# A change to a kernel

A Trainium2 kernel in Tile. Each change is traced through the code before it is run; then its result is given, and at the end why.

## The inputs

From the reference program:

~~~python
D_MODEL = 1024
BATCH = 1
SEQ = 1024
DEPTH = 1
DEC_BATCH = 1
DEC_SEQ = 64
PAST_LEN = 1024
CHUNK = 64
N_PREV_CHUNKS = 8
BAND_PAST = N_PREV_CHUNKS * CHUNK
BAND = BAND_PAST + CHUNK
HEAD_DIM = 64
H_A = 8
H_B = 8
WIDTH_A = H_A * HEAD_DIM
WIDTH_B = H_B * HEAD_DIM
MIX_WIDTH = WIDTH_A + WIDTH_B
IN_COLS = 3 * WIDTH_A + 3 * WIDTH_B + H_B
REL_CLIP = 128
Q_BLOCK = 128
N_MEM = 256
H_M = 4
HEAD_DIM_M = D_MODEL // H_M
D_FF = 2816
CONV_W = 3
EPS = 1e-6
kernel_name = "hybrid_chunk_band_fox_stream_step"
_drawn_inputs = setup_inputs
def setup_inputs(seed: int = 0) -> dict:
    key = jax.random.key(seed)
    ks = jax.random.split(key, 32)
    f32 = jnp.float32
    L = DEPTH
    la = min(BAND_PAST, PAST_LEN)
    def nrm(k, shape, scale=1.0):
        return jax.random.normal(k, shape, f32) * scale
    def gain(k, shape):
        return 1.0 + 0.1 * nrm(k, shape)
    return {
        'x_prompt': nrm(ks[0], (BATCH, SEQ, D_MODEL)),
        'x_sample': nrm(ks[1], (DEC_BATCH, DEC_SEQ, D_MODEL)),
        'cache_a_k': nrm(ks[2], (L, DEC_BATCH, la, H_A, HEAD_DIM)),
        'cache_a_v': nrm(ks[3], (L, DEC_BATCH, la, H_A, HEAD_DIM)),
        'cache_b_k': nrm(ks[4], (L, DEC_BATCH, PAST_LEN, H_B, HEAD_DIM)),
        'cache_b_v': nrm(ks[5], (L, DEC_BATCH, PAST_LEN, H_B, HEAD_DIM)),
        'cache_b_logf': jax.nn.log_sigmoid(3.0 + nrm(ks[6], (L, DEC_BATCH, PAST_LEN, H_B))),
        'cache_mem_k': nrm(ks[7], (L, DEC_BATCH, N_MEM, H_M, HEAD_DIM_M)),
        'cache_mem_v': nrm(ks[8], (L, DEC_BATCH, N_MEM, H_M, HEAD_DIM_M)),
        'state_conv': nrm(ks[9], (L, DEC_BATCH, CONV_W - 1, D_FF)),
        'mem_prompt': nrm(ks[10], (BATCH, N_MEM, D_MODEL)),
        'w_in': nrm(ks[11], (L, D_MODEL, IN_COLS), D_MODEL ** -0.5),
        'b_f': 3.0 + 0.1 * nrm(ks[12], (L, H_B)),
        'g_qa': gain(ks[13], (L, HEAD_DIM)),
        'g_ka': gain(ks[14], (L, HEAD_DIM)),
        'rel_bias': nrm(ks[15], (L, H_A, 2 * REL_CLIP + 1), 0.1),
        'g_qb': gain(ks[16], (L, HEAD_DIM)),
        'g_kb': gain(ks[17], (L, HEAD_DIM)),
        'w_o': nrm(ks[18], (L, MIX_WIDTH, D_MODEL), MIX_WIDTH ** -0.5),
        'g_norm1': gain(ks[19], (L, D_MODEL)),
        'g_norm2': gain(ks[20], (L, D_MODEL)),
        'g_mem': gain(ks[21], (L, D_MODEL)),
        'w_mq': nrm(ks[22], (L, D_MODEL, D_MODEL), D_MODEL ** -0.5),
        'w_mkv': nrm(ks[23], (L, D_MODEL, 2 * D_MODEL), D_MODEL ** -0.5),
        'g_mq': gain(ks[24], (L, HEAD_DIM_M)),
        'g_mk': gain(ks[25], (L, HEAD_DIM_M)),
        'w_mo': nrm(ks[26], (L, D_MODEL, D_MODEL), D_MODEL ** -0.5),
        'g_norm3': gain(ks[27], (L, D_MODEL)),
        'w_up': nrm(ks[28], (L, D_MODEL, 2 * D_FF), D_MODEL ** -0.5),
        'w_conv': nrm(ks[29], (L, CONV_W, D_FF), CONV_W ** -0.5),
        'b_conv': nrm(ks[30], (L, D_FF), 0.02),
        'w_down': nrm(ks[31], (L, D_FF, D_MODEL), D_FF ** -0.5),
    }
def setup_inputs(seed=0):
    import zlib
    import numpy as np
    out = dict(_drawn_inputs(seed))
    spreads = {}
    factors = {'cache_b_logf': 2.864,
     'g_qa': 7.228,
     'rel_bias': 8.0,
     'g_norm2': 4.99,
     'g_mq': 4.36,
     'b_conv': 5.477}
    for name, (base, spread) in spreads.items():
        noise = np.random.default_rng([zlib.crc32(name.encode()), seed]).standard_normal(out[name].shape)
        drawn = base * np.exp(spread * noise) if base else spread * noise
        out[name] = __import__('jax').numpy.asarray(drawn.astype(out[name].dtype))
    for name, factor in factors.items():
        out[name] = (out[name] * factor).astype(out[name].dtype)
    return out
~~~

## The kernel

This version passes the check below. Parts that the changes do not touch are left out, as marked.

~~~python
from contextlib import ExitStack
import concourse.bass as bass
import concourse.tile as tile
from concourse import mybir
from concourse._compat import with_exitstack
F32 = mybir.dt.float32
F32R = mybir.dt.float32r
ACT = mybir.ActivationFunctionType
ALU = mybir.AluOpType
AX = mybir.AxisListType
PSUM = bass.MemoryType.PSUM
DRAM = bass.MemoryType.DRAM
P = 128
T = 1024
S = 64
N = T + S
D = 1024
KT = 8
NT = T // P
NF = 22
PAIRS = (0, 1, 2, 3, 4, 5, 6, 7)
SAMPLES = (4, 7, 5, 6, 0, 1, 3, 2)
SLOW = 7
LEFT = (0, 0, 0, 15)
PER = (4, 8, 9, 12, 6, 5, 6, 0, 0)
STAGE, MIXES = 4, 8
EPS = 1e-6
NEG = -1e30
# ... lines 29 to 34 stand in the diff
    act, dve, pool, pe = nc.scalar, nc.vector, nc.gpsimd, nc.tensor
    def f32(ap):
        return ap.bitcast(F32)
    act.preload_act_table_set("natural_log_exp_and_others")
    const = ctx.enter_context(tc.tile_pool(name="const", bufs=1, side="left"))
    dram = ctx.enter_context(tc.tile_pool(name="dram", bufs=1, space=DRAM))
# ... lines 41 to 44 left out
    gcol = const.tile([P, 4, KT], F32, name="gcol")
# ... lines 46 to 57 left out
    def rsq(pl, ms, out, n, rows=P):
# ... lines 59 to 61 left out
        act.activation(y, y, ACT.Exp, scale=-0.5)
        dve.tensor_tensor(a, ms, y, op=ALU.mult)
        dve.scalar_tensor_tensor(a, a, -0.5, y, op0=ALU.mult, op1=ALU.mult)
        dve.scalar_tensor_tensor(out, a, 1.5, y, op0=ALU.add, op1=ALU.mult)
    small = ctx.enter_context(tc.tile_pool(name="small", bufs=1, side="left"))
# ... lines 67 to 69 left out
    flog = small.tile([P, 9, 8], F32, name="flog")
    ctok = small.tile([P, NT, 8], F32, name="ctok")
    stok = small.tile([P, 4], F32, name="stok")
    msum, rmem, emem = (small.tile([P, 2], F32, name=x) for x in ("msum", "rmem", "emem"))
# ... lines 74 to 80 stand in the diff
    def bank(tag):
        return ps.tile([P, 512], F32, name=tag, bufs=1 if tag in ("tq", "O") else 2)
    left = ExitStack()
    xp = left.enter_context(tc.tile_pool(name="xp", bufs=1, side="left"))
    wp = left.enter_context(tc.tile_pool(name="wp", bufs=1, side="left"))
    x2 = [xp.tile([P, KT, T], F32R, name=f"x{n}") for n in ("hi", "lo")]
    xs = xp.tile([P, KT, 2, S], F32R, name="xs")
    def load_w(p, k):
        nw = 392 if p == 0 else 384
        raw = wp.tile([P, 392], F32, name="wraw", bufs=4)
        nc.sync.dma_start(raw[:, :nw], i["w0"][k] if p == 0 else i["w1"][p - 1, k])
        return raw
    def split_w(p, k, raw):
        nw = 392 if p == 0 else 384
        hi = wp.tile([P, 392], F32R, name="whi", bufs=12)
        lo = wp.tile([P, 392], F32R, name="wlo", bufs=12)
# ... lines 97 to 111 left out
        dve.tensor_scalar(msum, msum, EPS, None, op0=ALU.add)
        rsq(wk, msum, rmem, 2)
        dve.tensor_scalar(emem, msum, EPS, None, op0=ALU.mult)
# ... lines 115 to 119 left out
    def stats_end(t0, t1):
        ms = wk.tile([P, 9], F32, name="ms1", bufs=2)
# ... lines 122 to 128 left out
            raw = f32(wk.tile([P, 4, 2, P], F32R, name=("pth", "ptl")[z], bufs=2)).rearrange("p k a t -> p k (a t)")
# ... lines 130 to 134 left out
        dst = [xs[:, k, a] for a in range(2)] if c == 4 else [a[:, k, c * 256:(c + 1) * 256] for a in x2]
        split_x(*dst, raw[:, k % 4], k)
    def columns(c, z, raw=None):
        raw = raw or load_x(c, z)
# ... lines 139 to 148 left out
        raw = wa.tile([P, T], F32, name="bias", bufs=2)[:, :784].rearrange("p (k c) -> p k c", k=2)
# ... lines 150 to 167 left out
        def __init__(self):
            self.kh = wa.tile([P, 2, 256], F32R, name="kh", bufs=5)
            self.kl = wa.tile([P, 2, 256], F32R, name="kl", bufs=5)
            self.v = wa.tile([P, 2, 2, 2, 64], F32R, name="v", bufs=5)
            self.q = wa.tile([P, 2, 256], F32R, name="q", bufs=2)
    groups = {}
    def squares(src, rows):
        sq = wk.tile([P, 256], F32, name="sq", bufs=2)
# ... lines 176 to 193 left out
    def gained(hi, lo, src, g, rows=slice(0, P)):
        act.activation(hi, src, ACT.Copy, scale=g)
        dve.scalar_tensor_tensor(lo, src[rows], g[rows], f32(hi[rows]), op0=ALU.mult, op1=ALU.subtract)
# ... lines 197 to 207 left out
    def place(main, subs):
        for n, f in enumerate(main):
            f()
            for at, g in subs:
                if at == n:
                    g()
# ... lines 214 to 223 left out
        raw = wa.tile([P, 256], F32, name="qkraw", bufs=2)
        act.copy(raw, pj[:, 0:256])
        sq = squares(pj[:, 0:256], P)
# ... lines 227 to 262 left out
        sq = squares(sm[:, 0:256], S)
# ... lines 264 to 286 left out
        act.activation(z, z, ACT.Exp, scale=-1.0)
# ... lines 288 to 299 left out
        for c0 in range(0, 9, 4):
# ... lines 301 to 308 left out
        for n, dst in ((T, negc), (N, negs)):
# ... lines 310 to 344 left out
    mixes = {}
    class Attn:
        def __init__(self, p, g, h):
            self.p, self.g, self.h = p, g, h
            self.lo = max(0, 2 * g - 4) if p < 4 else 0
# ... lines 350 to 369 left out
            sp = ps.tile([P, 2, 512], F32, name="S", bufs=1).rearrange("p a b -> p (a b)")
# ... lines 371 to 403 left out
                hi = wk.tile([P, 4, 2, P], F32R, name="pth", bufs=2)
                lo = wk.tile([P, 4, 2, P], F32R, name="ptl", bufs=2)
# ... lines 406 to 442 left out
    todo, late, turns, ends, extra, held = [], [], [], [], [], []
    def substeps(slow=False):
        sc = todo[0].scores() if todo else []
# ... lines 446 to 449 left out
        first = held[:]
# ... lines 451 to 486 left out
        subs = substeps()
# ... lines 488 to 495 left out
    left = ExitStack()
    mp = left.enter_context(tc.tile_pool(name="mp", bufs=1, side="left"))
    kmd = dram.tile([4, 2, P, 256], F32, name="kmd")
    vmd = dram.tile([2, P, T], F32, name="vmd")
    mem = [mp.tile([P, KT, 256], F32R, name=f"m{n}") for n in ("hi", "lo")]
# ... lines 501 to 503 left out
        raw = wk.tile([P, N], F32, name="s", bufs=4)[:, :1024].rearrange("p (k t) -> p k t", k=4)
# ... lines 505 to 508 left out
        raw = mp.tile([P, 4, 256], F32, name="mwraw", bufs=2)
# ... lines 510 to 512 left out
        raw = wraw[n, y // 2][:, 2 * (y % 2):2 * (y % 2) + 2]
        hi = mp.tile([P, 2, 256], F32R, name="mwhi", bufs=6)
        lo = mp.tile([P, 2, 256], F32R, name="mwlo", bufs=6)
# ... lines 516 to 532 left out
        rows_ = slice(t * P, (t + 1) * P)
# ... lines 534 to 537 left out
            sq = wk.tile([P, 256], F32, name="sq", bufs=2)
# ... lines 539 to 556 left out
    class Sample:
        def __init__(self, p):
            self.p = p
            self.ctx = 512 if p < 4 else T
            self.nc = self.ctx // 512
            self.ck, self.cv = (i["cak"], i["cav"]) if p < 4 else (i["cbk"], i["cbv"])
# ... lines 563 to 624 left out
            sp = ps.tile([P, 2, 512], F32, name="S", bufs=1)
# ... lines 626 to 650 left out
            hi = wk.tile([P, 4, 2, P], F32R, name="pth", bufs=2)[:, :, c % 2]
            lo = wk.tile([P, 4, 2, P], F32R, name="ptl", bufs=2)[:, :, c % 2]
# ... lines 653 to 657 left out
        def sum(self, c):
            last = c == self.nc
            if c == 0:
                self.op = ps.tile([P, 2, P], F32, name="O", bufs=1).rearrange("p a b -> p (a b)")
            rows_, n = (S, 1) if last else (P, 4)
# ... lines 663 to 668 left out
                t = wk.tile([P, 64], F32, name="st", bufs=2)
# ... lines 670 to 674 left out
        def out(self):
            tq = bank("PT").rearrange("p (a b) -> p a b", a=4)
# ... lines 677 to 680 left out
    line = []
# ... lines 682 to 710 left out
    assert not (todo or late or turns or ends)
    heads.close()
    rest = ExitStack()
    mq = rest.enter_context(tc.tile_pool(name="mq", bufs=1, side="right"))
    smix = mq.tile([P, 8, S], F32, name="smix")
# ... lines 716 to 725 stand in the diff
        def fetch(self):
            while len(self.raws) < 3 and self.n + len(self.raws) < len(srcs):
                raw = self.pl.tile([P, 4, P], F32, name="raw", bufs=3)
                nc.sync.dma_start(raw, srcs[self.n + len(self.raws)])
                self.raws.append(raw)
        def upto(self, n):
            while self.n < min(n, len(srcs)):
                raw = self.raws.pop(0)
# ... lines 734 to 748 stand in the diff
                pe.matmul(out()[:, :cn], w[a][:, k % 4], x[b][k][:, c0:c0 + cn], start=k == 0 and n == 0, stop=k == KT - 1 and n == 2)
            if end and k % 4 == 3:
                stream.done(j + k // 4)
        return [lambda k=k: piece(k) for k in range(KT)]
# ... lines 753 to 759 stand in the diff
            return self.t
    mixr = []
    first = [Product(2 * m, mixr, c, c == 2) for m, c in ((0, 0), (0, 1))]
    def parts(pl, name):
        return [[pl.tile([P, N + 4], F32R, name=f"{name}{x}{k}")[:, :N] for k in range(KT)] for x in range(2)]
# ... lines 765 to 774 stand in the diff
        raws = {}
        def load_mix(k):
            raws[k] = stage.tile([P, T], F32, name="mraw", bufs=STAGE)
            nc.sync.dma_start(raws[k], mixd[k])
        def split_mix(k):
            act.copy(mixr[0][k][:, 0:T], raws[k])
            dve.tensor_tensor(mixr[1][k][:, 0:T], raws[k], f32(mixr[0][k][:, 0:T]), op=ALU.subtract)
# ... lines 782 to 787 left out
        return ha, [lambda k=k: split_load(k) for k in range(KT)], x
    old, mixes_todo, ha = [], [], None
    todo = first[:]
    for x in range(len(samples) + 1):
        if not line and ha is None:
            ha, mixes_todo, early_x = open_left()
        cur = samples[x] if x < len(samples) else None
        nxt = samples[x + 1] if x + 1 < len(samples) else None
# ... lines 796 to 802 left out
        subs = new[:1] + old[:1] + new[1:2] + old[1:2] + new[2:3] + old[2:-1] + new[3:] + fin[:1] + old[-1:] + fin[1:]
# ... lines 804 to 817 left out
    for k in range(KT):
        act.copy(mixr[0][k][:, T:N], smix[:, k])
        dve.tensor_tensor(mixr[1][k][:, T:N], smix[:, k], f32(mixr[0][k][:, T:N]), op=ALU.subtract)
    rest.close()
    right.close()
    x1d = dram.tile([8, P, N], F32, name="x1d")
    xd = dram.tile([8, P, N], F32, name="x2d")
    hb = ctx.enter_context(tc.tile_pool(name="hb", bufs=1, side="right"))
# ... lines 826 to 838 stand in the diff
        r = deferred[:]
        deferred.clear()
        return r
    def project(j, x, order, firsts, res, out, nxt, gi, accs, after):
        acc = [row(tag) for tag in accs]
        for n, (m, c) in enumerate(order):
            c0, cn = CHUNKS[c]
            xr = row("qhi", 768)
            xr, xo = xr[:, 0:cn], xr[:, 384:384 + cn]
            if firsts and n == 0:
                xr = early_x
            else:
                nc.sync.dma_start(xr, res[m, :, c0:c0 + cn])
            if n < len(firsts):
                g = firsts[n]
            else:
                g = Product(j + 2 * m, x, c, c == 2, "PT" if firsts and n < 4 else "pj")
            yield g
            g = g.t[:, :cn]
            dve.tensor_tensor(xo, g, xr, op=ALU.add)
            nc.sync.dma_start(out[m, :, c0:c0 + cn], xo)
            hi, lo = (nxt[z][m][:, c0:c0 + cn] for z in range(2))
            act.activation(hi, xo, ACT.Copy, scale=gcol[:, gi, m:m + 1])
            dve.scalar_tensor_tensor(lo, xo, gcol[:, gi, m:m + 1], f32(hi), op0=ALU.mult, op1=ALU.subtract)
            if m == 0:
                act.activation(acc[c][:, :cn], xo, ACT.Square, scale=1.0 / 32)
            else:
                sq = row("qlo", cn)
                act.activation(sq, xo, ACT.Square, scale=1.0 / 32)
                pool.tensor_tensor(acc[c][:, :cn], acc[c][:, :cn], sq, op=ALU.add)
            if m == KT - 1:
                deferred.append((4, lambda c=c: after(c, acc[c])))
# ... lines 871 to 877 stand in the diff
        for t in range(3):
            rows = min(P, cn - t * P)
            pe.matmul(st[:rows, t], acc[:, t * P:t * P + rows], ones[:, 0:2], start=True, stop=True)
            dve.tensor_scalar(e2[:rows, 3 * c + t:3 * c + t + 1], st[:rows, t, 0:1], EPS, EPS, op0=ALU.add, op1=ALU.mult)
    for n, g in enumerate(project(0, mixr, ORDER, first, i["xT"], x1d, h2, 1, ("kSh", "kSl", "vSh"), after_o)):
        if n > 1 or g in todo:
            place(g.pieces, take())
# ... lines 885 to 891 stand in the diff
            return (kmd if what[1] == "P" else i["cmk"])[h].rearrange("d p t -> p d t")
        return (vmd if what[1] == "P" else i["cmv"])[:, :, h * 256:(h + 1) * 256].rearrange("b p d -> p b d")
    def load_kv(h, what):
        kvraw[h, what] = f32(tmp("kvraw", [P, 2, 256]))
        nc.sync.dma_start(kvraw[h, what], kv_src(h, what))
    def split_kv(h, what):
        raw = kvraw.pop((h, what))
        kv[h, what] = [tmp(what + x, [P, 2, 256]) for x in "hl"]
        act.copy(kv[h, what][0], raw)
        pool.tensor_tensor(kv[h, what][1], raw, f32(kv[h, what][0]), op=ALU.subtract)
    class Mem:
        def __init__(self, h, c):
            self.h, self.c = h, c
            self.c0, self.cn = CHUNKS[c]
            self.rows = [min(P, self.cn - t * P) for t in range(3)]
            self.parts = [(0, 384, "P")] if c < 2 else [(0, 256, "P"), (256, 320, "S")]
        def query(self):
# ... lines 909 to 912 left out
            for d in range(2):
                g = Product(16 + 4 * h + 2 * d, h2, self.c, self.c == 2)
                def end(d=d, g=g):
# ... lines 916 to 924 left out
        def norm(self):
            st = bank("PT").rearrange("p (t z) -> p t z", z=2)
            ms = pl.tile([P, 3], F32, name="ms", bufs=2)
# ... lines 928 to 939 left out
                self.sp = ps.tile([P, 2, 512], F32, name="S", bufs=1)
# ... lines 941 to 962 left out
        def turn(self, t):
# ... lines 964 to 969 left out
            if t == 2:
                for b in range(2):
                    act.copy(self.p2[0][:, b, :cn], self.pts[b][:, :cn])
                    dve.tensor_tensor(self.p2[1][:, b, :cn], self.pts[b][:, :cn], f32(self.p2[0][:, b, :cn]), op=ALU.subtract)
        def value(self, d):
            op = bank(("O", "tq")[d])
            for a0, a1, which in self.parts:
                v = kv[self.h, "v" + which]
                n = 0
                for b in range(2):
# ... lines 980 to 988 stand in the diff
            r += [(0, lambda: v.value(0)), (1, lambda: v.value(1))]
        if u:
            r += [(2, lambda: u.score(0)), (4, lambda: u.score(1)), (5, u.norm), (6, lambda: u.score(2)),
                  (8, lambda: u.soft(0)), (8, lambda: u.soft(1)), (9, lambda: u.soft(2)),
                  (11, lambda: u.turn(0)), (12, lambda: u.turn(1)), (13, lambda: u.turn(2))]
        return r
    mems = [Mem(h, c) for h in range(4) for c in range(3)]
    KINDS = ("kP", "vP", "kS", "vS")
# ... lines 997 to 999 left out
    for n, u in enumerate(mems):
        h, c = u.h, u.c
        a, b = (mems[n - 1] if n else None), (mems[n - 2] if n > 1 else None)
        subs = attending(a, b) + take()
        def move(h, what):
            split_kv(h, what)
            x = kinds.index((h, what)) + 2
            if x < len(kinds):
                load_kv(*kinds[x])
        if c == 0:
            subs.append((8, lambda: move(h, "kP")))
        elif c == 1:
            subs += [(5, lambda: move(h, "vP")), (14, lambda: move(h, "kS"))]
# ... lines 1013 to 1087 stand in the diff
            for j in range(1, 3):
# ... lines 1089 to 1132 stand in the diff
def in_order(tc):
    last = {}
    for ins in list(tc.nc.cur_bb.bb.instructions):
        engine = str(ins.engine).split(".")[-1]
        if ins.outs and engine in last:
            out = getattr(ins.outs[0], "bass_ap", None)
            if out is not None and f"{engine} {out.tensor.name.rpartition('_')[0]}" in ORDERED:
                tc.add_manual_dep(ins, last[engine], mybir.DependencyInfo(
                    mybir.DependencyClass.NoSync, mybir.DependencyReason.DATA), reason="order")
        last[engine] = ins.name
# ... lines 1143 to 1146 left out
def _pack(x):
# ... lines 1148 to 1152 left out
    parts = []
# ... lines 1154 to 1186 left out
    cv = r["conv"].transpose(1, 0, 2).reshape(2816, 4).T
# ... lines 1188 to 1199 left out
    return tuple(np.ascontiguousarray(v) for v in out)
# ... lines 1201 to 1211 left out
    for name, shape in _OUTS.items():
# ... lines 1213 to 1217 left out
~~~

## The check

Each version is built for the chip and then run in the instruction-level simulator with its race detector on. The run must end, and the outputs must be finite and agree with the reference within bounds. A version can fail by a data race, a semaphore race, a deadlock, NaN or inf, wrong values, a read of memory that it has not written, or a refusal by the build. The simulator fills memory that was never written with NaN and refuses most reads of bytes that still belong to an earlier tile. Tile gives a tile its slot at its first write; tiles of one tag take their slots in the order in which the code first writes them, while other ready work may be reordered; a deadlock over slots is found when the kernel is built.

## Change 1, to the kernel above

~~~diff
--- before.py
+++ after.py
@@ -29,6 +29,9 @@
 BIG = 3e38
 SPLIT = ((0, 0), (0, 1), (1, 0))
 CHUNKS = ((0, 384), (384, 384), (768, 320))
+H, Q = N // 2, N // 4
+ROWS = (0, 4, 1, 5, 2, 6, 3, 7)
+NG = NF // 2
 @with_exitstack
 def hybrid_step(ctx: ExitStack, tc: tile.TileContext, i: dict, o: dict):
     nc = tc.nc
@@ -74,7 +77,8 @@
     dve.memset(flog, 0.0)
     dve.memset(ssq, 1.0)
     right = ExitStack()
-    ps = ctx.enter_context(tc.tile_pool(name="ps", bufs=1, space=PSUM))
+    banks = ExitStack()
+    ps = banks.enter_context(tc.tile_pool(name="ps", bufs=1, space=PSUM))
     wk = right.enter_context(tc.tile_pool(name="wk", bufs=1, side="right"))
     heads = ExitStack()
     wa = heads.enter_context(tc.tile_pool(name="wa", bufs=1, side="right"))
@@ -716,10 +720,9 @@
     samples = [Sample(p) for p in SAMPLES]
     samples[0].load()
     step(0, [samples[0].prep, lambda: samples[0].splitk(0)])
-    late_left = ExitStack()
+    late_left, mixes = ExitStack(), ExitStack()
     stream = None
-    srcs = [i[n][m][:, 4 * c:4 * c + 4] for n, nm in (("w_o", 8), ("w_mq", 8), ("w_mo", 8)) for m in range(nm) for c in range(2)]
-    srcs += [i["w_up"][m][:, 4 * c:4 * c + 4] for f in range(NF) for m in (f, NF + f) for c in range(2)]
+    srcs = [i[n][m][:, 4 * c:4 * c + 4] for n, ms in (("w_o", range(8)), ("w_mq", range(8)), ("w_mo", ROWS), ("w_mo", ROWS)) for m in ms for c in range(2)]
     class Stream:
         def __init__(self, pl):
             self.pl, self.raws, self.tiles, self.n = pl, [], {}, 0
@@ -734,15 +737,15 @@
                 hi = self.pl.tile([P, 4, P], F32R, name="hi", bufs=4)
                 lo = self.pl.tile([P, 4, P], F32R, name="lo", bufs=4)
                 act.copy(hi, raw)
-                pool.tensor_tensor(lo, raw, f32(hi), op=ALU.subtract)
+                (dve if self.n >= 48 else pool).tensor_tensor(lo, raw, f32(hi), op=ALU.subtract)
                 self.tiles[self.n] = hi, lo
                 self.n += 1
                 self.fetch()
         def done(self, j):
             self.tiles.pop(j)
             self.upto(j + 5)
-    def gemm(out, j, x, c, end):
-        c0, cn = CHUNKS[c]
+    def gemm(out, j, x, chunk, end):
+        c0, cn = chunk
         def piece(k):
             w = stream.tiles[j + k // 4]
             for n, (a, b) in enumerate(SPLIT):
@@ -753,7 +756,7 @@
     class Product:
         def __init__(self, j, x, c, end, tag="pj"):
             self.tag, self.t = tag, None
-            self.pieces = gemm(self.out, j, x, c, end)
+            self.pieces = gemm(self.out, j, x, CHUNKS[c] if isinstance(c, int) else c, end)
         def out(self):
             if self.t is None:
                 self.t = bank(self.tag)
@@ -765,10 +768,10 @@
     def open_left():
         nonlocal stream
         left.close()
-        ha = late_left.enter_context(tc.tile_pool(name="ha", bufs=1, side="left"))
         stream = Stream(late_left.enter_context(tc.tile_pool(name="wr", bufs=1, side="left")))
         x = late_left.enter_context(tc.tile_pool(name="x0", bufs=1, side="left")).tile([P, 384], F32, name="x0")
         nc.sync.dma_start(x, i["xT"][0, :, 0:384])
+        ha = mixes.enter_context(tc.tile_pool(name="ha", bufs=1, side="left"))
         stage = rest.enter_context(tc.tile_pool(name="stage", bufs=1, side="left"))
         mixr.extend(parts(ha, "a"))
         stream.fetch()
@@ -826,13 +829,15 @@
     pl = ctx.enter_context(tc.tile_pool(name="pl", bufs=1, side="right"))
     ones = hb.tile([P, P], F32, name="ones")
     dve.memset(ones, 1.0)
-    def wide():
-        return [[t[:, k] for k in range(KT)] for t in (hb.tile([P, KT, N], F32R, name=x) for x in ("hhi", "hlo"))]
+    queries = ExitStack()
+    hq = queries.enter_context(tc.tile_pool(name="hq", bufs=1, side="right"))
     BUFS = {"qhi": 2, "qlo": 2, "kvraw": 2, "s": 3}
     def tmp(tag, shape):
+        if tag in ("vSh", "vSl"):
+            return pl.tile([P, 2, Q], F32R, name=tag)[:, :, :shape[2]]
         return pl.tile(shape, F32R, name=tag, bufs=BUFS.get(tag, 1))
     def row(tag, n=384):
-        shape = [P, 2, 384] if tag in ("qhi", "qlo") else [P, 2, 256]
+        shape = [P, 2, 384] if tag in ("qhi", "qlo", "sq", "pth", "ptl") else [P, 2, Q if tag in ("vSh", "vSl") else 256]
         return f32(tmp(tag, shape)).rearrange("p a b -> p (a b)")[:, :n]
     deferred = []
     def take():
@@ -871,7 +876,7 @@
     ORDER = [(0, 0), (0, 1), (1, 0), (0, 2), (1, 1), (1, 2)] + [(m, c) for m in range(2, 8) for c in range(3)]
     e2 = hb.tile([P, 9], F32, name="e2")
     dve.memset(e2, 1.0)
-    h2 = wide()
+    h2 = [[t[:, k] for k in range(KT)] for t in (hq.tile([P, KT, N], F32R, name=x) for x in ("hhi", "hlo"))]
     def after_o(c, acc):
         c0, cn = CHUNKS[c]
         st = bank("PT").rearrange("p (t z) -> p t z", z=2)
@@ -885,7 +890,14 @@
     gq = hb.tile([P, 2], F32, name="gq")
     nc.sync.dma_start(gq, i["g_mq"])
     dve.tensor_scalar(gq, gq, 1.0 / 16, None, op0=ALU.mult)
-    oT = parts(ha, "a")
+    mixes.close()
+    halves_ = ExitStack()
+    fp = late_left.enter_context(tc.tile_pool(name="fp", bufs=1, side="left", reuse_waits="tile"))
+    gp_ = halves_.enter_context(tc.tile_pool(name="gp", bufs=1, side="left", reuse_waits="tile"))
+    def half_row(n, dt=F32R):
+        return fp.tile([P, H], dt, name=f"f{n}")[:, :H]
+    oT = [[[half_row(8 * p + k) if z == 0 else gp_.tile([P, H], F32R, name=f"g{8 * p + k}")[:, :H] for k in range(KT)] for p in range(2)]
+          for z in range(2)]
     kv, kvraw = {}, {}
     def kv_src(h, what):
         if what[0] == "k":
@@ -980,9 +992,12 @@
                     for x, y in SPLIT:
                         pe.matmul(op[:, a0:a1], v[x][:, b, d * P:(d + 1) * P], self.p2[y][:, b, a0:a1], start=n == 0, stop=n == 5)
                         n += 1
-            dst = [oT[z][2 * self.h + d][:, self.c0:self.c0 + self.cn] for z in range(2)]
-            act.copy(dst[0], op[:, :self.cn])
-            dve.tensor_tensor(dst[1], op[:, :self.cn], f32(dst[0]), op=ALU.subtract)
+            for z in range(2):
+                a, b = max(self.c0, z * H), min(self.c0 + self.cn, z * H + H)
+                if a < b:
+                    hi, lo = (oT[z][x][2 * self.h + d][:, a - z * H:b - z * H] for x in range(2))
+                    act.copy(hi, op[:, a - self.c0:b - self.c0])
+                    dve.tensor_tensor(lo, op[:, a - self.c0:b - self.c0], f32(hi), op=ALU.subtract)
     def attending(u, v):
         r = []
         if v:
@@ -1013,75 +1028,227 @@
         else:
             subs.append((8, lambda: move(h, "vS")))
         place(u.query(), subs)
-    h3 = wide()
-    norms = {}
-    def after_mo(c, acc):
-        cn = CHUNKS[c][1]
-        st = bank("PT")[:, :cn]
-        pe.matmul(st, ones, acc[:, :cn], start=True, stop=True)
-        ms, y, a = row("qlo", 768), row("qlo", 768), None
-        ms, y, a = ms[:, 0:cn], ms[:, 384:384 + cn], y[:, 0:cn]
-        dve.tensor_scalar(ms, st, EPS, None, op0=ALU.add)
-        act.activation(y, ms, ACT.Ln)
+    queries.close()
+    hr = ctx.enter_context(tc.tile_pool(name="hr", bufs=1, side="right", reuse_waits="tile"))
+    PLACES = ("11", "21", "12", "22")
+    def wide_rows(b, p, dt=F32R):
+        return hr.tile([P, 4, H], dt, name=f"h{b}{p}")
+    h3 = {b: [wide_rows(b, p) for p in range(2)] for b in PLACES[:2]}
+    accs, rs = [None, None], [None, None]
+    g3 = [gcol[:, 2, m:m + 1] for m in range(KT)]
+    def halves(ap):
+        return ap.rearrange("p (z q) -> p z q", z=2)
+    def both(w):
+        return w[:, :, :Q]
+    def like(ap, src):
+        return ap if len(src.shape) == 2 else halves(ap)
+    def long_row(tag):
+        return row(tag, 768)[:, :H]
+    def evict_mo(m, z, q0, q1, src, x):
+        x = x[:, q0:q1]
+        dve.tensor_tensor(like(x, src), src, like(x, src), op=ALU.add)
+        nc.sync.dma_start(xd[m, :, z * H + q0:z * H + q1], x)
+        if m == ROWS[0]:
+            if accs[z] is None:
+                accs[z] = long_row(("sq", "pth")[z])
+            act.activation(accs[z][:, q0:q1], x, ACT.Square, scale=1.0 / 32)
+        else:
+            sq = long_row("qlo")[:, :q1 - q0]
+            act.activation(sq, x, ACT.Square, scale=1.0 / 32)
+            pool.tensor_tensor(accs[z][:, q0:q1], accs[z][:, q0:q1], sq, op=ALU.add)
+    def two_parts(hi, lo, t, e=None):
+        act.copy(hi, t)
+        (e or dve).tensor_tensor(lo, t, f32(hi), op=ALU.subtract)
+    def gained_parts(m, hi, lo, x):
+        act.activation(hi, x, ACT.Copy, scale=g3[m])
+        dve.scalar_tensor_tensor(lo, x, g3[m], f32(hi), op0=ALU.mult, op1=ALU.subtract)
+    def quarter_of(b, j):
+        return h3[b][0][:, j], h3[b][1][:, j]
+    last = attending(mems[-1], mems[-2])
+    for w, m in enumerate(ROWS):
+        x = long_row("qhi")
+        nc.sync.dma_start(x, x1d[m, :, 0:H])
+        for q in range(2):
+            n = 2 * w + q
+            g = Product(32 + 2 * w, oT[0], (q * Q, Q), q == 1)
+            subs = [(at - 8 * n, f) for at, f in last if 0 <= at - 8 * n < 8] + take()
+            if n == 2:
+                subs += [(0, lambda: mems[-1].value(0)), (1, lambda: mems[-1].value(1))]
+            place(g.pieces, subs)
+            evict_mo(m, 0, q * Q, q * Q + Q, g.t[:, :Q], x)
+        gained_parts(m, *quarter_of(PLACES[m // 4], m % 4), x)
+    for _, f in take():
+        f()
+    banks.close()
+    ps = ctx.enter_context(tc.tile_pool(name="ps2", bufs=1, space=PSUM, reuse_waits="tile"))
+    class Slots:
+        def __init__(self, makers):
+            self.free = [(m, None) for m in makers]
+        def take(self):
+            make, x = self.free.pop(0)
+            return x if make is None else make()
+        def give(self, x):
+            self.free.append((None, x))
+    wides = Slots([lambda n=n: ps.tile([P, 2, 512], F32, name=f"W{n}") for n in range(4)])
+    def norm3(z):
+        w = wides.take()
+        for q in range(2):
+            pe.matmul(w[:, q, :Q], ones, accs[z][:, q * Q:q * Q + Q], start=True, stop=True)
+        a, y = (long_row("qlo") for _ in range(2))
+        rs[z] = long_row(("ptl", "sq")[z])
+        dve.tensor_scalar(halves(a), both(w), EPS, None, op0=ALU.add)
+        act.activation(y, a, ACT.Ln)
         act.activation(y, y, ACT.Exp, scale=-0.5)
-        dve.tensor_tensor(a, ms, y, op=ALU.mult)
+        dve.tensor_tensor(a, a, y, op=ALU.mult)
         dve.scalar_tensor_tensor(a, a, -0.5, y, op0=ALU.mult, op1=ALU.mult)
-        if c == 0:
-            norms[0] = f32(tmp("pth", [P, 2, 384])).rearrange("p a b -> p (a b)")
-            norms[1] = f32(tmp("ptl", [P, 2, 384])).rearrange("p a b -> p (a b)")
-        dve.scalar_tensor_tensor(rstd(c), a, 1.5, y, op0=ALU.add, op1=ALU.mult)
-    def rstd(c, a=0, b=None):
-        cn = CHUNKS[c][1]
-        return norms[c // 2][:, (c % 2) * 384 + a:(c % 2) * 384 + (cn if b is None else b)]
-    last = attending(mems[-1], mems[-2])
-    for n, g in enumerate(project(32, oT, ORDER, [], x1d, xd, h3, 2, ("kPh", "kPl", "kSh"), after_mo)):
-        subs = [(at - 8 * n, f) for at, f in last if 0 <= at - 8 * n < 8] + take()
-        if n == 2:
-            subs += [(0, lambda: mems[-1].value(0)), (1, lambda: mems[-1].value(1))]
-        place(g.pieces, subs)
-    rows_ = [ha.tile([P, N + 4], F32R, name=f"a{x}{k}") for x in range(2) for k in range(KT)]
-    y = [f32(r) for r in rows_[:8]]
-    acts = [[rows_[8 + 2 * b + z][:, :N] for z in range(2)] for b in range(2)]
-    gps = [f32(rows_[12 + b]) for b in range(2)]
-    ts = [f32(rows_[14 + b]) for b in range(2)]
-    cw = pl.tile([P, 2, 384], F32R, name="sq")
-    cw = f32(cw).rearrange("p a b -> p (a b)")
-    cw, cv, sc = (cw[:, a * NF:b * NF].rearrange("p (f j) -> p f j", f=NF) for a, b in ((0, 4), (4, 8), (8, 10)))
+        dve.scalar_tensor_tensor(rs[z], a, 1.5, y, op0=ALU.add, op1=ALU.mult)
+        wides.give(w)
+    CHAIN = {"M1": "X", "M6": "X", "M7": "X", "M4": "X", "M2": "T", "M5": "Z", "M3": "Z"}
+    order = [(n, x) for n in range(NF) for x in ("M1", "M2", "M6", "M5", "M7", "M3", "M4")]
+    def stream_place(tag):
+        return stream.pl.tile([P, 4, P], F32 if tag == "raw" else F32R, name=tag, bufs=3 if tag == "raw" else 4).rearrange("p k c -> p (k c)")
+    def flat(tag):
+        if tag in ("vSh", "vSl"):
+            return pl.tile([P, 2, Q], F32R, name=tag).rearrange("p a b -> p (a b)")[:, :512]
+        return tmp(tag, [P, 2, 256]).rearrange("p a b -> p (a b)")
+    raws = Slots([lambda: f32(flat("kvraw"))] * 2 + [lambda x=x: f32(flat(x)) for x in ("vSh", "vSl")] + [lambda: stream_place("raw")] * 3)
+    parts_ = Slots([lambda x=x: (flat(x + "h"), flat(x + "l")) for x in ("kP", "vP", "kS")]
+                   + [lambda: (stream_place("hi"), stream_place("lo"))] * 4)
+    def quarter(n, q):
+        f = n // 2 + n % 2 * NF
+        return i["w_up"][f + q // 2 * NG][:, q % 2 * 4:q % 2 * 4 + 4].rearrange("p k c -> p (k c)")
+    loads = [(n, q) for n in range(NF) for q in (0, 1, 2, 3)]
+    quarters = {}
+    def load_more():
+        while raws.free and loads:
+            n, q = loads.pop(0)
+            t = quarters[n, q] = raws.take()
+            nc.sync.dma_start(t, quarter(n, q))
+    ops = {}
+    def prepare(g):
+        if g >= len(order):
+            return
+        n, what = order[g]
+        a11, a12, a21, a22 = (quarters.get((n, q)) for q in range(4))
+        src = {"M1": a11, "M2": a12, "M5": a21, "M6": a11, "M7": a21, "M3": a12, "M4": a22}[what]
+        if what == "M6":
+            dve.tensor_tensor(a21, a21, a22, op=ALU.add)
+            dve.tensor_tensor(a11, a21, a11, op=ALU.subtract)
+        if what == "M7":
+            dve.tensor_tensor(a21, a22, a11, op=ALU.subtract)
+        if what == "M3":
+            dve.tensor_tensor(a12, a12, a11, op=ALU.subtract)
+            raws.give(a11)
+        hi, lo = ops[n, what] = parts_.take()
+        two_parts(hi, lo, src)
+        if what in ("M3", "M7", "M4"):
+            raws.give(src)
+        load_more()
+    tsum = {}
+    def right(what, j):
+        if what in ("M1", "M2", "M3", "M5"):
+            return quarter_of({"M1": "11", "M2": "21", "M5": "12", "M3": "22"}[what], j)
+        return tsum[what][j]
+    chains = {}
+    def product(key, what, a, k, rights, begin, end):
+        chain = key, CHAIN[what]
+        if chain not in chains:
+            chains[chain] = wides.take()
+        w = chains[chain]
+        fresh, final = what in ("M1", "M2", "M5"), what in ("M4", "M2", "M3")
+        for z in range(2):
+            for j in range(k):
+                for x, (p, b) in enumerate(SPLIT):
+                    pe.matmul(w[:, z, :Q], a(p, j), rights[j][b][:, z * Q:z * Q + Q],
+                              start=fresh and begin and j == 0 and x == 0, stop=final and end and j == k - 1 and x == 2, skip_group_check=True)
+        return w
+    AHEAD = 5
+    h3.update({b: [wide_rows(b, p) for p in range(2)] for b in PLACES[2:]})
+    told = [half_row(k, F32) for k in range(KT)]
+    tsum["M6"] = [(half_row(8 + j), half_row(12 + j)) for j in range(4)]
+    t12 = {}
+    def t_sums(m, x):
+        j = m % 4
+        if m < 4:
+            t = t12[j] = f32(pl.tile([P, 2, Q], F32R, name=("vSh", "vSl")[j % 2])).rearrange("p a b -> p (a b)")
+            dve.scalar_tensor_tensor(t, x, g3[m], told[j], op0=ALU.mult, op1=ALU.subtract)
+            two_parts(*quarter_of("12", j), t)
+        else:
+            t = t12[j]
+            dve.scalar_tensor_tensor(t, x, g3[m], t, op0=ALU.mult, op1=ALU.subtract)
+            two_parts(*tsum["M6"][j], t)
+            gained_parts(m, *quarter_of("22", j), x)
+            dve.tensor_tensor(told[j], t, told[j], op=ALU.subtract)
+            dve.tensor_tensor(told[4 + j], told[4 + j], t, op=ALU.subtract)
+    for w_, m in enumerate(ROWS):
+        nc.sync.dma_start(told[m], xd[m, :, 0:H])
+        act.mul(told[m], told[m], g3[m])
+    for n, m in enumerate(ROWS):
+        x = long_row("qhi")
+        nc.sync.dma_start(x, x1d[m, :, H:N])
+        w = wides.take()
+        for q in range(2):
+            place(gemm(lambda: w[:, q], 48 + 2 * n, oT[1], (q * Q, Q), q == 1), [])
+            if n == 0 and q == 0:
+                norm3(0)
+        evict_mo(m, 1, 0, H, both(w), x)
+        wides.give(w)
+        t_sums(m, x)
+    load_more()
+    for g in range(3):
+        prepare(g)
+    halves_.close()
+    gr = late_left.enter_context(tc.tile_pool(name="gr", bufs=1, side="left", reuse_waits="tile"))
+    tsum["M7"] = [tuple(gr.tile([P, H], F32R, name=f"t3{j}{p}")[:, :H] for p in range(2)) for j in range(4)]
+    gps, ts = ([gr.tile([P, N + 4], F32, name=f"{x}{z}") for z in range(2)] for x in ("gp", "t"))
+    def t3_parts():
+        for j in range(4):
+            two_parts(*tsum["M7"][j], told[j])
+    def t4_parts():
+        tsum["M4"] = []
+        for j in range(4):
+            lo = row_part("pth") if j == 0 else half_row(3 + j)
+            tsum["M4"].append((half_row(j), lo))
+            two_parts(*tsum["M4"][j], told[4 + j])
+    def row_part(tag):
+        return tmp(tag, [P, 2, 384]).rearrange("p a b -> p (a b)")[:, :H]
+    temps = Slots([lambda x=x: long_row(x) for x in ("qhi", "qhi", "qlo", "qlo")] + [lambda: half_row(7, F32)])
+    cst = f32(tmp("s", [P, 256]))
+    cw, cv, sc = (cst[:, a * NF:b * NF].rearrange("p (f j) -> p f j", f=NF) for a, b in ((0, 4), (4, 8), (8, 10)))
     nc.sync.dma_start(cw, i["conv"])
     nc.sync.dma_start(sc, i["state"])
-    def segments(c):
-        c0, cn = CHUNKS[c]
-        return [(c0, c0 + cn, 2)] if c < 2 else [(c0, T, 2), (T, N, 4)]
-    class Tile:
-        def __init__(self, f):
-            self.f = f
-            self.a = acts[f % 2]
-            self.todo = [(m, c) for m in range(8) for c in range(3)]
-            self.raw = []
-        def load_down(self):
+    ad = dram.tile([NF, P, N], F32, name="ad")
+    SEGMENTS = (((0, H, 2),), ((0, T - H, 2), (T - H, H, 4)))
+    def add(out, w, t, op=ALU.add):
+        dve.tensor_tensor(halves(out), both(w), halves(t), op=op)
+    class Gate:
+        def __init__(self, n):
+            f = n // 2
+            self.f, self.have = (f, f + NG), [0, 0]
+        def into(self, r, z, w, t):
+            gp = gps[r]
+            if self.have[r] == 0:
+                pool.memset(gp[:, 0:2], 0.0)
+                pool.tensor_copy(gp[:, T + 2:T + 4], sc[:, self.f[r]])
+            if t is None:
+                add(gp[:, 2:2 + H], w, rs[0], ALU.mult)
+            elif z == 0:
+                add(gp[:, 2:2 + H], w, t)
+            else:
+                a = 2 + H
+                dve.tensor_tensor(gp[:, a:a + Q], w[:, 0, :Q], t[:, 0:Q], op=ALU.add)
+                dve.tensor_tensor(gp[:, a + Q:T + 2], w[:, 1, 0:T - H - Q], t[:, Q:T - H], op=ALU.add)
+                dve.tensor_tensor(gp[:, T + 4:N + 4], w[:, 1, T - H - Q:Q], t[:, T - H:H], op=ALU.add)
+            self.have[r] += 1
+            if self.have[r] == 2:
+                self.conv(r)
+        def conv(self, r):
+            f, gp, t = self.f[r], gps[r], ts[r]
             for z in range(2):
-                raw = f32(tmp("kvraw", [P, 2, 256])).rearrange("p a b -> p (a b)")
-                nc.sync.dma_start(raw, i["w_down"][self.f, :, z * 512:(z + 1) * 512])
-                self.raw.append(raw)
-        def split_down(self):
-            b = self.f % 2
-            tags = (("kPh", "kPl", "vPh", "vPl"), ("kSh", "kSl", "vSh", "vSl"))[b]
-            self.wd = [[tmp(tags[2 * x + z], [P, 2, 256]).rearrange("p a b -> p (a b)") for z in range(2)] for x in range(2)]
-            for z in range(2):
-                act.copy(self.wd[0][z], self.raw[z])
-                pool.tensor_tensor(self.wd[1][z], self.raw[z], f32(self.wd[0][z]), op=ALU.subtract)
-        def run(self, prev):
-            f = self.f
-            gp, t = gps[f % 2], ts[f % 2]
-            self.load_down()
-            pool.memset(gp[:, 0:2], 0.0)
-            pool.tensor_copy(gp[:, T + 2:T + 4], sc[:, f])
-            for c in range(3):
-                g = Product(48 + 4 * f, h3, c, c == 2)
-                place(g.pieces, [(3, lambda: prev and prev.down(2)), (7, lambda: prev and prev.down(2))] + take())
-                c0 = CHUNKS[c][0]
-                for a, b, sh in segments(c):
-                    dve.tensor_tensor(gp[:, a + sh:b + sh], g.t[:, a - c0:b - c0], rstd(c, a - c0, b - c0), op=ALU.mult)
+                if r == 0 or z:
+                    for a, b, s in SEGMENTS[z]:
+                        dst = gp[:, z * H + a + s:z * H + b + s]
+                        dve.tensor_tensor(dst, dst, rs[z][:, a:b], op=ALU.mult)
             pool.tensor_copy(cv[:, f, 0:2], gp[:, T:T + 2])
             pool.tensor_copy(cv[:, f, 2:4], gp[:, N + 2:N + 4])
             act.activation(t[:, 0:N + 2], gp[:, 0:N + 2], ACT.Identity, scale=cw[:, f, 0:1], bias=cw[:, f, 3:4])
@@ -1089,44 +1256,185 @@
                 dve.scalar_tensor_tensor(t[:, 0:N + 2], gp[:, j:N + 2 + j], cw[:, f, j:j + 1], t[:, 0:N + 2],
                                          op0=ALU.mult, op1=ALU.add)
             act.activation(t[:, 0:N + 2], t[:, 0:N + 2], ACT.Silu)
-            for c in range(3):
-                c0 = CHUNKS[c][0]
-                for a, b, sh in segments(c):
-                    pool.tensor_tensor(t[:, a + sh - 2:b + sh - 2], t[:, a + sh - 2:b + sh - 2], rstd(c, a - c0, b - c0), op=ALU.mult)
-            for c in range(3):
-                c0, cn = CHUNKS[c]
-                g = Product(48 + 4 * f + 2, h3, c, c == 2)
-                place(g.pieces, [(3, lambda: prev and prev.down(2)), (7, lambda: prev and prev.down(2))] + take())
-                r = row("qhi", cn)
-                for a, b, sh in segments(c):
-                    dve.tensor_tensor(r[:, a - c0:b - c0], g.t[:, a - c0:b - c0], t[:, a + sh - 2:b + sh - 2], op=ALU.mult)
-                act.copy(self.a[0][:, c0:c0 + cn], r)
-                pool.tensor_tensor(self.a[1][:, c0:c0 + cn], r, f32(self.a[0][:, c0:c0 + cn]), op=ALU.subtract)
-            self.split_down()
-        def down(self, n):
-            f = self.f
-            for m, c in self.todo[:n]:
-                c0, cn = CHUNKS[c]
-                d = bank(("PT", "O", "PT", "tq")[(m * 3 + c) % 4])
-                for z, (x, w) in enumerate(SPLIT):
-                    pe.matmul(d[:, :cn], self.wd[x][m // 4][:, (m % 4) * P:(m % 4 + 1) * P], self.a[w][:, c0:c0 + cn], start=z == 0, stop=z == 2)
-                dst = y[m][:, c0:c0 + cn]
-                if f == 0:
-                    xr = row("qlo", cn)
-                    nc.sync.dma_start(xr, xd[m, :, c0:c0 + cn])
-                    dve.tensor_tensor(dst, d[:, :cn], xr, op=ALU.add)
-                else:
-                    dve.tensor_tensor(dst, d[:, :cn], dst, op=ALU.add)
-                if f == NF - 1:
-                    nc.sync.dma_start(o["yT"][m, :, c0:c0 + cn], dst)
-            del self.todo[:n]
-    prev = None
-    for f in range(NF):
-        u = Tile(f)
-        u.run(prev)
-        prev = u
-    prev.down(24)
+            for z in range(2):
+                for a, b, s in SEGMENTS[z]:
+                    dst = t[:, z * H + a + s - 2:z * H + b + s - 2]
+                    dve.tensor_tensor(dst, dst, rs[z][:, a:b], op=ALU.mult)
+    gates = [Gate(n) for n in range(0, NF, 2)]
+    kept = {}
+    def value(gate, r, z, w, t):
+        g = ts[r]
+        for a, b, s in SEGMENTS[z]:
+            dst = g[:, z * H + a + s - 2:z * H + b + s - 2]
+            if w is not None:
+                add(dst, w, dst, ALU.mult)
+            else:
+                dve.tensor_tensor(dst, t[:, a:b], dst, op=ALU.mult)
+            nc.sync.dma_start(ad[gate.f[r], :, z * H + a:z * H + b], dst)
+    def finish(n, what, w):
+        gate, is_gate = gates[n // 2], n % 2 == 0
+        if what in ("M1", "M5", "M6"):
+            kept[n, what] = temps.take()
+            act.copy(halves(kept[n, what]), both(w))
+            return
+        r, z, other = {"M2": (0, 0, "M1"), "M7": (1, 1, "M5"), "M3": (0, 1, "M6"), "M4": (1, 0, None)}[what]
+        t = kept.pop((n, other), None)
+        if is_gate:
+            gate.into(r, z, w, t)
+        elif t is None:
+            value(gate, r, z, w, None)
+        else:
+            add(t, w, t)
+            value(gate, r, z, None, t)
+        if t is not None:
+            temps.give(t)
+        if what != "M7":
+            wides.give(chains.pop((n, CHAIN[what])))
+    prepared = 3
+    for g, (n, what) in enumerate(order):
+        hi_lo = ops.pop((n, what))
+        w = product(n, what, lambda p, j: hi_lo[p][:, j * P:(j + 1) * P], 4, [right(what, j) for j in range(4)], True, True)
+        parts_.give(hi_lo)
+        if g == 0:
+            t3_parts()
+            norm3(1)
+            t4_parts()
+        finish(n, what, w)
+        while prepared < min(len(order), g + 1 + AHEAD):
+            prepare(prepared)
+            prepared += 1
     nc.sync.dma_start(o["conv"], cv)
+    DOWN = ("M2", "M1", "M5", "M3", "M6", "M7", "M4")
+    steps = [(what, f) for what in DOWN for f in range(NG)]
+    rights_ = Slots([lambda n=n: (half_row(n), half_row(n + 1)) for n in (8, 10)] + [lambda: (row_part("qhi"), row_part("qhi"))])
+    tall = [gp.rearrange("p (z c) -> p z c", z=2)[:, z, :H] for gp in gps + ts for z in range(2)]
+    tall += [half_row(n, F32) for n in range(8)]
+    def y_of(m, z):
+        return tall[m + 8 * z]
+    freed = [t[:, j] for t in [wide_rows(b, p, F32) for b in PLACES for p in range(2)] for j in range(4)]
+    freed += [half_row(n, F32) for n in range(12, 16)] + [gr.tile([P, H], F32, name=f"t3{j}{p}")[:, :H] for j in range(4) for p in range(2)]
+    acts = {b: freed[NG * x:NG * x + NG] for x, b in enumerate(("B21", "B11", "B12", "B22"))}
+    LOADS_B = {"M2": "B21", "M1": "B11", "M5": "B12", "M3": "B22"}
+    def load_b(what, f):
+        if what in LOADS_B:
+            b = LOADS_B[what]
+            z = (int(b[2]) - 1) * H
+            nc.sync.dma_start(acts[b][f], ad[f + (int(b[1]) - 1) * NG, :, z:z + H])
+    sums = [row("qlo", 768)[:, :512], row("qlo", 768)[:, :512]] + [row(x, 768)[:, :512] for x in ("pth", "ptl", "sq")]
+    sums += [f32(flat(x)) for x in ("vSh", "vSl", "vPh", "vPl", "kSh", "kSl")]
+    raws = Slots([lambda: f32(flat("kvraw"))] * 2 + [lambda: stream_place("raw")] * 3)
+    parts_ = Slots([lambda: (stream_place("hi"), stream_place("lo"))] * 4 + [lambda: (flat("kPh"), flat("kPl"))])
+    NEEDS = {"M2": ("A12",), "M1": ("A11",), "M5": ("A21", "A22"), "M3": ("A11", "A12"), "M6": (), "M7": ("A22",), "M4": ("A22",)}
+    loads = [(s, a) for s, (what, f) in enumerate(steps) for a in NEEDS[what]]
+    downs = {}
+    def load_a():
+        while loads:
+            s, a = loads[0]
+            f = steps[s][1]
+            if a == "A21":
+                t = sums[f]
+            elif raws.free:
+                t = raws.take()
+            else:
+                break
+            loads.pop(0)
+            downs[s, a] = t
+            r, c = int(a[1]) - 1, int(a[2]) - 1
+            nc.sync.dma_start(t, i["w_down"][f + c * NG, :, r * 512:r * 512 + 512])
+    down_ops = {}
+    def prepare_down(s):
+        if s >= len(steps):
+            return
+        what, f = steps[s]
+        S = sums[f]
+        a = {x: downs.pop((s, x)) for x in NEEDS[what]}
+        b11, b12, b21, b22_ = (acts[b][f] for b in ("B11", "B12", "B21", "B22"))
+        if what == "M5":
+            dve.tensor_tensor(S, S, a["A22"], op=ALU.add)
+            dve.tensor_tensor(b12, b12, b11, op=ALU.subtract)
+        if what == "M3":
+            dve.tensor_tensor(S, S, a["A11"], op=ALU.subtract)
+            dve.tensor_tensor(a["A12"], a["A12"], S, op=ALU.subtract)
+        if what == "M6":
+            dve.tensor_tensor(b22_, b22_, b12, op=ALU.subtract)
+        if what == "M7":
+            dve.tensor_tensor(a["A22"], a["A22"], S, op=ALU.subtract)
+            dve.tensor_tensor(b11, b22_, b11, op=ALU.subtract)
+        if what == "M4":
+            dve.tensor_tensor(b21, b21, b22_, op=ALU.subtract)
+        left = {"M2": "A12", "M1": "A11", "M3": "A12", "M7": "A22", "M4": "A22"}.get(what)
+        left = a[left] if left else S
+        right = {"M2": b21, "M1": b11, "M5": b12, "M3": b22_, "M6": b22_, "M7": b11, "M4": b21}[what]
+        la, ra = parts_.take(), rights_.take()
+        two_parts(*la, left)
+        two_parts(*ra, right)
+        down_ops[s] = la, ra
+        for x in NEEDS[what]:
+            if x != "A21":
+                raws.give(a[x])
+    def finish_down(what, m, w):
+        k, z = {"M2": (m, 0), "M1": (m, 0), "M5": (m + 4, 1), "M3": (m, 1), "M6": (m, 1), "M7": (m + 4, 1), "M4": (m + 4, 0)}[what]
+        dst = y_of(k, z)
+        if what == "M1":
+            p = y_of(m + 4, 0)
+            act.copy(halves(p), both(w))
+            later.extend([lambda: pool.tensor_tensor(y_of(m, 1), y_of(m, 1), p, op=ALU.add),
+                          lambda: pool.tensor_tensor(y_of(m + 4, 1), y_of(m + 4, 1), p, op=ALU.add)])
+            later.extend([lambda q=q: residual(m, q) for q in range(2)])
+        add(dst, w, dst)
+        if what in ("M1", "M6", "M7", "M4"):
+            nc.sync.dma_start(o["yT"][k, :, z * H:z * H + H], dst)
+    def residual(m, q):
+        c = slice(q * Q, q * Q + Q)
+        nc.sync.dma_start(early_x[:, :Q], xd[m + 4, :, c])
+        pool.tensor_tensor(y_of(m + 4, 0)[:, c], y_of(m + 4, 0)[:, c], early_x[:, :Q], op=ALU.add)
+    later = []
+    for f in range(NG):
+        load_b("M2", f)
+    load_a()
+    for s in range(2):
+        prepare_down(s)
+        load_a()
+    for m in range(8):
+        for z in range(2):
+            if m < 4 or z:
+                nc.sync.dma_start(y_of(m, z), xd[m, :, z * H:z * H + H])
+    ws = [wides.take() for _ in range(4)]
+    for m in range(4):
+        chains.update({(m, c): ws[m] for c in "XTZ"})
+    opening = {"M2", "M1", "M5", "M6"}
+    closing = {"M2", "M1", "M3", "M4"}
+    for s, (what, f) in enumerate(steps):
+        if f < NG - 1:
+            prepare_down(s + 2)
+            load_a()
+            nxt = DOWN.index(what) + 1
+            if nxt < len(DOWN):
+                load_b(DOWN[nxt], f)
+                if f == NG - 2:
+                    load_b(DOWN[nxt], NG - 1)
+        if f == NG - 1:
+            continue
+        for m in range(4):
+            for x in ((s,) if f < NG - 2 else (s, s + 1)):
+                la, ra = down_ops[x]
+                first, final = steps[x][1] == 0, steps[x][1] == NG - 1
+                for z in range(2):
+                    for y, (p, b) in enumerate(SPLIT):
+                        pe.matmul(ws[m][:, z, :Q], la[p][:, m * P:(m + 1) * P], ra[b][:, z * Q:z * Q + Q],
+                                  start=first and y == 0 and what in opening, stop=final and y == 2 and what in closing, skip_group_check=True)
+            if f == NG - 2:
+                finish_down(what, m, ws[m])
+        for x in ((s,) if f < NG - 2 else (s, s + 1)):
+            la, ra = down_ops.pop(x)
+            parts_.give(la)
+            rights_.give(ra)
+        if f == NG - 2:
+            prepare_down(s + 3)
+            load_a()
+        if later:
+            later.pop(0)()
+    assert not later
     late_left.close()
     in_order(tc)
 ORDERED = {"Activation xhi", "Pool xhi", "DVE xlo", "Activation whi", "DVE wlo", "Pool wlo", "SP wraw", "DVE v"}
~~~

### Trace

1. Hunks in order.
- New globals `H`=544, `Q`=272, `ROWS`, `NG`=11.
- PSUM pool `ps` moves to the stack `banks`.
- The name `mixes` is rebound to an ExitStack; `srcs` becomes 64 entries, with `w_mo` listed twice in `ROWS` order.
- The stream's low split moves to DVE from entry 48; `gemm` takes a (start, count) pair.
- `ha` opens after `wr` and `x0`.
- `h2` moves to `hq`; tags `vSh`/`vSl` widen to 2x272.
- `oT` becomes half rows in `fp` and `gp`; `value` splits its output at column 544.
- The tail (w_mo, norm 3, up, down) is rewritten with seven-product block multiplication, `ps2` tiles `W0`-`W3`, pool `gr`, DRAM tile `ad`, and `Slots`.

2. Pools. Left order is `wr`, `x0`, `ha`, `stage`. `rest.close()` removes `stage`, then `mixes.close()` removes `ha`: last in, first out. `ha` held 16x4368 = 69888 bytes. `fp` holds 16x2176 = 34816, and so does `gp`. Later `gr` holds 8x2176 + 4x4368 = 34880, so `fp`+`gr` = 69696, under the old figure. On the right, `hq` is 2x8x1088x4 = 69632 and `hr` is 8x8704 = 69632. `vSh`/`vSl` add 256 bytes together. `W0`-`W3` take two banks each, eight in all, after `banks.close()`; no printed line calls `bank` after that.

3. Do the rebound names hurt? `right.close()` runs before `def right`. `mixes = {}` belongs to Attn, and `assert not (todo or late or turns or ends)` stands before the rebinding. Its uses are left out, so this rests on that assert.

4. w_mo, first half. Product n=0 reads `oT[0]` columns 0:272. Are rows 6 and 7 complete? mems[9] covers 0:384, and its value ran in the last turn of the mems loop. n=1 reads 272:544, which needs mems[10] (384:768); its `value` calls sit at 0 and 1 of n=0. mems[11] starts at column 768 and goes only to `oT[1]`, at n=2. Stream entries 32..47 are popped only at q==1. `accs[0]` takes tag "sq" after n=0, behind `u.norm` at position 5; the body of `soft` is left out.

5. w_mo, second half. `told` takes f0..f7 and `tsum["M6"]` takes f8..f15, formerly `oT[0]`, whose last readers come earlier in the code. `oT[1]` lies in `gp`, which is closed only afterwards. In `t_sums`, j=0: at m=0, t = B12-B11 goes to "12"; at m=4, t = B22-(B12-B11) = T2. Then `told[0]` = T2-B11 = B22-B12, and `told[4]` = B21-T2. `ROWS` puts 4 right after 0, so two t12 buffers on `vSh`/`vSl` suffice. `norm3(0)` takes a second wide tile, leaving two free.

6. Is `t4_parts` overwriting its own source? j=0: hi f0, lo "pth", source f4. j=1: lo f4, already read. j=2: lo f5, source f6. j=3: lo f6, source f7. f7 then serves `temps`. f0..f3 were read by `t3_parts` before. "pth" held `accs[1]`, last read in `norm3(1)`, which is called between the two. `rs[1]` takes "sq" after `accs[0]` is finished. No slot cycle here.

7. Up algebra. a21 becomes S1 = A21+A22, and a11 becomes S2 = S1-A11. M7 takes a22-S2 = A11-A21, and M3 takes A12-S2. Chain X gives P1, then P1+P6, then +P7, then +A22(B21-T2), which is C21. M2 plus kept M1 is C11. M7 plus kept P5 is C22. Chain Z (P5+P3) plus kept M6 is C12. `start` is set only for M1, M2 and M5; each half occupies its own bank, so no first matmul clears another group's bits, a danger the Trainium skill's PSUM page names. The hardware allows reads in mid group when synchronised, as that page says, and Tile orders them.

8. Slots in up. At most three wide tiles for one n; M2, M3 and M4 give theirs back. `parts_` has seven and at most five wait. `raws` has seven: n=0 takes four and n=1 three; (1,3) loads when M7 of n=0 gives back a21, before M6 of n=1. At most two `temps` are kept.

9. Gate edges. z=1: gp 546:818 gets 272, 818:1026 gets 208, 1028:1092 gets 64; the sources are 0:208 and 208:272. Columns 1026:1028 hold the state, 0:2 are zero. r=1, z=0 is multiplied by `rs[0]` on arrival and skipped by `if r == 0 or z`; every other half is scaled once. `value` for M4 multiplies width 544 as 2x272. All four halves of each gate reach `ad`, with f in 0..21.

10. Down algebra. y(m,0) = x+P2+P1. P1 goes to y(m+4,0) and, through `later`, to y(m,1) and y(m+4,1). M5 adds P5 to y(m+4,1). M3 adds P5+P3 to y(m,1). M6 restarts and adds P6. M7 adds P6+P7. M4 completes y(m+4,0) with A22(B21-T2). All four blocks agree with the plain product. In M7, A22-S2 = A11-A21 and T2-B11 = B22-B12. Good.

11. Does `later` empty before its results are stored? There are 16 entries: one pops after M1's last turn, ten during M5, five by f=4 of M3. The P1 additions precede the residual on the same y(m+4,0), and M6's store comes later. `early_x[:, :Q]` is 272 of 384 columns, in a pool still open.

12. Down pipeline. Prologue prepares 0 and 1; s=0..9 prepares 2..11, then s+3=12; s=11 prepares 13. Each is prepared once. At most three are outstanding: `rights_` has three and `parts_` five. B11[0] loads at s=0 and is needed at s=9; f=10 loads at f=9. A loads follow step order, so the five raws serve the earliest step first; M3's two fit. `sums` counts 2+3+6 = 11. `freed` counts 32+4+8 = 44 = 4x11. `tall` counts 16; y(m,0) for m<4 and every y(m,1) are loaded by DMA, and the rest are first written by the copy of P1.

13. Operands. Every `pool` operand is SBUF. DVE takes one PSUM input at a time. Matmul operands are F32R outputs of ACT or DVE, except the F32 ones in `norm3`. `cst` uses 220 of 256 columns.

14. Weighing. No fault followed from the printed lines. The riskiest access is the reuse of f4..f6 in `t4_parts`, closed by the shift `half_row(3 + j)`, which always lands on a row already read. What remains open is hidden use of `mixes` and "sq", and builder behaviour with `reuse_waits` or `act.mul` by a column. The forecast is a pass.

Verdict before the run: it passes the check (chance of passing: 77 in 100).

### Result

The version passed the check. It also gave the right result on a Trainium2 chip.

## Why change 1 passed

A near version deadlocked:

~~~text
DeadlockException: Deadlock detected!
Tile h110_19935 (needed by I-19990, InstDMACopy from kernel.py::1322) is waiting for a slot of tag 'h110' (without tag= or offset=, a tile's tag is its name) of pool 'hr' (bufs=1); all of that tag's slots are held by h110_19934.
Tile h111_19939 (needed by I-19994, InstDMACopy from kernel.py::1322) is waiting for a slot of tag 'h111' (without tag= or offset=, a tile's tag is its name) of pool 'hr' (bufs=1); all of that tag's slots are held by h111_19938.
[cut]
~~~

From that version to this one:

~~~diff
--- before.py
+++ after.py
@@ -1030,5 +1030,5 @@
         place(u.query(), subs)
     queries.close()
-    hr = ctx.enter_context(tc.tile_pool(name="hr", bufs=1, side="right"))
+    hr = ctx.enter_context(tc.tile_pool(name="hr", bufs=1, side="right", reuse_waits="tile"))
     PLACES = ("11", "21", "12", "22")
     def wide_rows(b, p, dt=F32R):
@@ -1312,5 +1312,5 @@
     def y_of(m, z):
         return tall[m + 8 * z]
-    freed = [wide_rows(b, p, F32)[:, j] for b in ("11", "21", "12", "22") for p in range(2) for j in range(4)]
+    freed = [t[:, j] for t in [wide_rows(b, p, F32) for b in PLACES for p in range(2)] for j in range(4)]
     freed += [half_row(n, F32) for n in range(12, 16)] + [gr.tile([P, H], F32, name=f"t3{j}{p}")[:, :H] for j in range(4) for p in range(2)]
     acts = {b: freed[NG * x:NG * x + NG] for x, b in enumerate(("B21", "B11", "B12", "B22"))}
~~~

The easiest place to break was the reuse of the `hr` rows as `freed`. The pool has `bufs=1`, so each name (`h110`, `h111`, …) has one slot. In the near version `wide_rows(b, p, F32)[:, j]` ran once per `j`, making four tiles of one tag where four views of one tile were meant. The first eleven of those views become `acts["B21"]`, loaded by `load_b("M2", f)` for all eleven `f` before any product of the down phase. The first tile stays live until its last use in M4, where `dve.tensor_tensor(b21, b21, b22_, op=ALU.subtract)` rewrites it and `two_parts(*ra, right)` then reads it. The second tile must be written for M2, far earlier in the chain, so its slot cannot come free. That is the message: `h110_19935`, needed by a DMA copy, waits for the slot held by `h110_19934`, and likewise for `h111`.

The passing line makes the tile once per (b, p) and slices it: `for t in [wide_rows(b, p, F32) for b in PLACES for p in range(2)] for j in range(4)`. That gives 8 tiles and 32 views, and each tag needs one new tile, whose predecessor (the up-projection operand) is finished earlier.

The deciding rule, one slot per tag at `bufs=1`, is stated by the message itself. The step also adds `reuse_waits="tile"` to the pool; its separate effect is not run.

The trace in hindsight. The forecast was right. No step decided it on the real risk: step 12 counted `freed` as "32+4+8 = 44", which is correct, but did not ask whether the 32 entries were views of 8 tiles or 32 tiles on 8 tags. Step 14 named another access as the riskiest.

Step 13 is false: "Matmul operands are F32R outputs of ACT or DVE". Pool also writes them: `(dve if self.n >= 48 else pool).tensor_tensor(lo, ...)` leaves stream entries 0 to 47 to Pool, and `split_kv` uses `pool.tensor_tensor`.

Steps 3 and 4 leaned on left-out lines, the uses of `mixes` and the body of `soft`. The pass settles those doubts for this run, with the build's acceptance of `reuse_waits` and of `act.mul` by a column.

To carry over. When a rewrite reuses a `bufs=1` pool through a comprehension, count the `tile()` calls per tag, not only the entries: several live tiles on a tag with one slot deadlock, while slices of one tile do not.
